# A change to a kernel

A Trainium2 kernel in Tile. Each change is traced through the code before it is run; then its result is given, and at the end why.

## The inputs

From the reference program:

~~~python
D_MODEL = 1024
BATCH = 1
SEQ = 1024
DEPTH = 2
GRID_W = 64
CTX_LEN = 256
HEAD_DIM = 64
N_Q_HEADS = 8
N_KV_HEADS = 2
Q_PER_KV = N_Q_HEADS // N_KV_HEADS
ATTN_WIDTH = N_Q_HEADS * HEAD_DIM
KV_WIDTH = N_KV_HEADS * HEAD_DIM
N_FOURIER_GROUPS = 8
FOURIER_GROUP_DIM = 64
FOURIER_WIDTH = N_FOURIER_GROUPS * FOURIER_GROUP_DIM
MIX_WIDTH = ATTN_WIDTH + FOURIER_WIDTH
IN_WIDTH = ATTN_WIDTH + 2 * KV_WIDTH + FOURIER_WIDTH
WINDOW = 128
BLOCK = 128
FFN_HIDDEN = -(-8 * D_MODEL // (3 * 256)) * 256
ROPE_THETA = 10000.0
ROPE_PAIRS_PER_AXIS = HEAD_DIM // 4
RMS_EPS = 1e-6
N_MOD = 6
NEG_INF = -1e30
kernel_name = 'hybrid_fourier_windowed_gqa_dit_block'
_drawn_inputs = setup_inputs
def setup_inputs(seed: int = 0) -> dict:
    key = jax.random.key(seed)
    ks = jax.random.split(key, 17)
    f32 = jnp.float32
    D = D_MODEL
    def nrm(k, shape, s):
        return jax.random.normal(k, shape, f32) * s
    return {
        'x': nrm(ks[0], (BATCH, SEQ, D), 1.0),
        'c': nrm(ks[1], (BATCH, D), 1.0),
        'ctx': nrm(ks[2], (BATCH, CTX_LEN, D), 1.0),
        'c_ctx': nrm(ks[3], (D,), 1.0),
        'w_ada': nrm(ks[4], (DEPTH, D, N_MOD * D), 0.5 * D ** -0.5),
        'b_ada': nrm(ks[5], (DEPTH, N_MOD * D), 0.02),
        'norm_pre_mix': 1.0 + nrm(ks[6], (DEPTH, D), 0.05),
        'norm_post_mix': 1.0 + nrm(ks[7], (DEPTH, D), 0.05),
        'norm_pre_ffn': 1.0 + nrm(ks[8], (DEPTH, D), 0.05),
        'norm_post_ffn': 1.0 + nrm(ks[9], (DEPTH, D), 0.05),
        'w_in': nrm(ks[10], (DEPTH, D, IN_WIDTH), D ** -0.5),
        'w_out': nrm(ks[11], (DEPTH, MIX_WIDTH, D), MIX_WIDTH ** -0.5),
        'w_fourier': nrm(ks[12], (DEPTH, N_FOURIER_GROUPS, FOURIER_GROUP_DIM, FOURIER_GROUP_DIM), FOURIER_GROUP_DIM ** -0.5),
        'sink': nrm(ks[13], (DEPTH, N_Q_HEADS), 0.5),
        'w_gate': nrm(ks[14], (DEPTH, D, FFN_HIDDEN), D ** -0.5),
        'w_up': nrm(ks[15], (DEPTH, D, FFN_HIDDEN), D ** -0.5),
        'w_down': nrm(ks[16], (DEPTH, FFN_HIDDEN, D), FFN_HIDDEN ** -0.5),
    }
def setup_inputs(seed=0):
    import zlib
    import numpy as np
    out = dict(_drawn_inputs(seed))
    spreads = {}
    factors = {'norm_pre_mix': 2.73, 'norm_post_mix': 2.752, 'norm_post_ffn': 2.807, 'sink': 64.0}
    for name, (base, spread) in spreads.items():
        noise = np.random.default_rng([zlib.crc32(name.encode()), seed]).standard_normal(out[name].shape)
        drawn = base * np.exp(spread * noise) if base else spread * noise
        out[name] = __import__('jax').numpy.asarray(drawn.astype(out[name].dtype))
    for name, factor in factors.items():
        out[name] = (out[name] * factor).astype(out[name].dtype)
    return out
~~~

## The kernel

This version passes the check below. Parts that the changes do not touch are left out, as marked.

~~~python
from itertools import chain
import numpy as np
import concourse.bacc as bacc
import concourse.bass as bass
import concourse.tile as tile
from concourse import mybir
from concourse.bass_utils import run_bass_kernel_spmd
F32 = mybir.dt.float32
F32R = mybir.dt.float32r
BF16 = mybir.dt.bfloat16
F16 = mybir.dt.float16
I32 = mybir.dt.int32
AF = mybir.ActivationFunctionType
ALU = mybir.AluOpType
AX = mybir.AxisListType
L = 2
P = 128
D = 1024
KD = D // P
S = 1024
C = 256
T = C + S
BW = 640
HD = 64
NB = S // P
HID = 2816
KH_ = HID // P
# ... lines 28 to 33 stand in the diff
def constants():
    f32 = np.float32
    c = np.zeros((P, NCONST), f32)
# ... lines 37 to 53 left out
    col = (pos % 64).astype(f32)
# ... lines 55 to 106 left out
def mix(*parts):
    live = [[g, 0, n] for g, n in parts]
    while live:
        p = min(live, key=lambda e: e[1] / e[2])
        c = next(p[0], StopIteration)
        if c is StopIteration:
            live.remove(p)
        else:
            p[1] += 1 if c is None else c
def run(*gens):
    for g in gens:
        for _ in g:
            pass
def steps(gen, n):
    for _ in range(n):
        next(gen, None)
def part(gen, n):
    for _ in range(n):
        if next(gen, StopIteration) is StopIteration:
            return
        yield
GRAIN = 0.6
ATT = (216, 184)
FILL = (160, 123)
def cost(m, k, w):
    return m * k * 3 * w / 2400
def units(gen, n):
    return part(gen, n), n
class Pair:
    def __init__(self, net, l, ctx, n, g, u, qs):
        self.net, self.nc, self.l, self.n, self.g, self.u, self.qs = net, net.nc, l, n, g, u, qs
        self.q0 = P * n if ctx else C + P * n
        self.k0, self.k1 = (0, 0) if ctx else (max(n - 1, 0), min(n + 2, NB))
        self.w = P * (self.k1 - self.k0)
        for blk in range(1 if ctx else (C + P * self.k1 - 1) // BW + 1):
# ... lines 142 to 145 left out
        self.su = net.sm.tile([P, 2], F32, tag="su", name="su")
        self.pp, self.pt, self.pv = [], [], None
    def score(self, h):
        net, nc, w, g, n = self.net, self.nc, self.w, self.g, self.n
# ... lines 150 to 164 left out
        sv = s[:, 511 - w:512 + C]
        hs = slice(h, h + 1)
        p = net.PP[net.npp % len(net.PP)][:, 0:w + C + 1]
        net.npp += 1
        self.pp.append(p[:, 1:])
# ... lines 170 to 177 stand in the diff
        n = min(2, len(self.kts) - 2 * j)
        for i in range(n):
            for h in range(2):
                o, k = 256 * i + P * h, P * (2 * j + i)
                nc.tensor.transpose(tp[:, o:o + P], self.pp[h][:, k:k + P], net.ident)
# ... lines 183 to 187 left out
    def value(self, j):
        net, nc = self.net, self.nc
        if j == 0:
            self.pv = net.ps.tile([P, 384], F32, tag="ps", name="pv")
        n, ph, pl = self.pt[j]
        for i in range(n):
            k = 2 * j + i
            for e, pt in enumerate((ph, pl)):
                nc.tensor.matmul(self.pv[:, 0:256], net.V[:, self.kts[k], self.g, :], pt[:, 256 * i:256 * i + 256],
                                 start=(k == 0 and e == 0), stop=(k == len(self.kts) - 1 and e == 1))
# ... lines 198 to 211 stand in the diff
        self.tc, self.nc, self.io = tc, tc.nc, io
        nc = self.nc
        (one, self.raw, self.w, self.tmp, self.rp, self.qsp, self.sm, self.sc, self.ps, *self.ar) = pools
        self.X = one.tile([P, KD, T], F32, name="X")
        self.arena = [None, None]
        self.new_arena(0)
        self.A = one.tile([P, 8 * BW + 4], F32, name="A")
# ... lines 219 to 221 left out
        self.rs = {}
        self.ready = set()
        self.PP = [self.A[:, 2560 + (BW + 1) * i:2560 + (BW + 1) * (i + 1)] for i in range(4)]
# ... lines 225 to 232 stand in the diff
        self.cT = one.tile([P, KD, 32], F32, name="cT")
        cin = one.tile([P, KD, 2], F32, name="cin")
        self.bada = one.tile([P, L, 48], F32, name="bada")
        self.gain = one.tile([P, L, 4, KD], F32, name="gain")
# ... lines 237 to 239 left out
        self.mod = [one.tile([P, 3, KD, 2, 2], F32, name=f"mod{l}") for l in range(L)]
        self.scl = [one.tile([P, 4, KD, 2], F32, name=f"scl{l}") for l in range(L)]
        self.fsc = [one.tile([P, 2, KD, 2], F32, name=f"fsc{l}") for l in range(L)]
        self.fpow = [one.tile([P, 2, 1], I32, name=f"fpow{l}") for l in range(L)]
# ... lines 244 to 253 stand in the diff
        nc.sync.dma_start(self.bada[:], io["bada"])
        sink = self.tmp.tile([P, L, 8], F32, tag="t", name="sink0")
        nc.sync.dma_start(sink[:], io["sink"])
        msk = self.tmp.tile([P, 2 * P], F32, tag="t", name="msk")
        nc.sync.dma_start(msk[:], io["const"][:, ML0:NCONST])
        self.ident = self.cst[:, ID0:ID0 + P]
        self.ones = self.cst[:, ON0:ON0 + P]
# ... lines 261 to 270 left out
        for i in range(3):
            row = slice(32 * i, 32 * i + 1)
            nc.vector.tensor_copy(self.sink[row], sink[row])
            if i < 2:
                nxt = slice(32 * i + 32, 32 * i + 33)
                part = self.tmp.tile([P, L, 8], BF16, tag="t", name="part")
# ... lines 277 to 283 left out
        self.H, g = self.arena[l % 2], self.new_arena(1 - l % 2)
# ... lines 285 to 289 left out
    def new_arena(self, i):
        self.arena[i] = self.ar[i].tile([P, 16 * BW], F32R, tag="arena", name=f"arena{i}")
        return self.arena[i]
    def both(self, arena, c0=0, c1=BW):
        return lambda k: tuple(arena[:, BW * (2 * k + i) + c0:BW * (2 * k + i) + c1] for i in range(2))
# ... lines 295 to 307 left out
            t = self.ps.tile([P, 512], F32, tag="ps", name="accn")
# ... lines 309 to 315 left out
    def weight(self, src, w=1024):
        nc = self.nc
        raw = self.raw.tile([P, 1024], F32, tag="raw", name="raw")
        nc.sync.dma_start(raw[:, 0:w], src)
        hi = self.w.tile([P, 1024], F32R, tag="w", name="hi")
        lo = self.w.tile([P, 1024], F32R, tag="w", name="lo")
        nc.scalar.copy(hi[:, 0:w], raw[:, 0:w])
        nc.vector.tensor_tensor(lo[:, 0:w], raw[:, 0:w], hi[:, 0:w].bitcast(F32), op=ALU.subtract)
        return hi, lo
    def power(self, out, bits, shift, top):
        nc, one, n = self.nc, float(1 << 23), bits.shape[1]
        e = self.pe[:, 0:n]
# ... lines 328 to 337 stand in the diff
        for j in range(2):
            nc.tensor.matmul(ps, self.ones, self.ss[:, j, a:b], start=(j == 0), stop=(j == 1))
        self.power(self.sp[l][:, :, a:b], ps.bitcast(I32), 24, 204)
    def load(self, l, i):
        raw = [self.raw.tile([P, 1024], F32, tag="raw", name="raw") for _ in range(2)]
        for j in range(2):
# ... lines 344 to 357 stand in the diff
            hi, lo = out(j)
# ... lines 359 to 366 stand in the diff
        parts(1, a22)
        yield
        nc.vector.tensor_tensor(a22, a21, a22, op=ALU.add)
        nc.vector.tensor_tensor(a21, a11, a21, op=ALU.subtract)
        nc.vector.tensor_tensor(a11, a22, a11, op=ALU.subtract)
        nc.vector.tensor_tensor(a12, a12, a11, op=ALU.subtract)
        parts(2, raw[0][:])
        yield
        parts(3, raw[1][:])
        yield
# ... lines 377 to 395 stand in the diff
                self.nc.sync.dma_start(tiles[j][:].rearrange("p (e n) -> p e n", e=2)[:, :, 0:n], self.copy(l, i, j, n))
        return [(tiles[j], 512 * c) for j, c in ((0, 0), (0, 1), (3, 0), (1, 0), (3, 1), (2, 0), (2, 1))]
    def gemm(self, jobs, x, n):
        t = 0
        for k in range(n):
            xh, xl = x(k)
            ks = slice(P * k, P * k + P)
            for parts, (hi, lo) in jobs:
                for i, (wt, xt) in enumerate(((hi, xh), (lo, xh), (hi, xl))):
                    for ps, a, b in parts:
                        self.nc.tensor.matmul(ps, wt[:, ks], xt[:, a:b],
                                              start=(k == 0 and i == 0), stop=(k == n - 1 and i == 2))
                        t += (b - a) / 2400
            if t > GRAIN and k < n - 1:
                yield t
                t = 0
        yield t
    def ada(self, l, units, ahead, spare):
# ... lines 414 to 416 left out
        def load():
            if todo:
                u, q = todo.pop(0)
                if spare:
                    raw = spare.pop(0)
                else:
                    raw = self.raw.tile([P, 1024], F32, tag="raw", name="wada")[:].rearrange("p (k n) -> p k n", k=2)
                self.loaded = nc.sync.dma_start(raw, self.io["wada0"][u, q].rearrange("p (k n) -> p k n", k=2))
                raws.append(raw)
        def finish(u, t):
            p2 = self.ps.tile([P, 8], F32, tag="ps", name="ada2")
# ... lines 428 to 441 left out
        for u in units:
            ps = self.ps.tile([P, 512], F32, tag="ps", name="ada")
            for q in range(4):
                load()
                raw = raws.pop(0)
# ... lines 447 to 457 left out
    def nj(self, l, a):
        return 1 if l == L - 1 and a > 0 else 2
    def factors(self, l, a, ks):
        nj = self.nj(l, a)
        nc, s, m = self.nc, self.scl[l][:, :, :, 0:nj], self.mod[l][:, a, ks, :, 0:nj]
        def gains(n):
            return self.gain[:, l, n, ks].unsqueeze(2).broadcast_to([P, ks.stop - ks.start, nj])
        if a == 0:
            nc.vector.scalar_tensor_tensor(s[:, 0, ks], m[:, :, 1], 1.0, gains(0), op0=ALU.add, op1=ALU.mult)
        elif a == 1:
            nc.vector.tensor_tensor(s[:, 1, ks], m[:, :, 0], gains(1), op=ALU.mult)
# ... lines 469 to 474 stand in the diff
        scl, sh = self.scl[l][:, 2, :, 0:nj], self.mod[l][:, 1, :, 1, 0:nj]
        m = self.sm.tile([P, 4], F32, tag="fm", name="fm")
        nc.vector.tensor_reduce(m[:, 0:1], scl, axis=AX.XY, op=ALU.max, apply_absolute_value=True)
# ... lines 478 to 495 stand in the diff
                c = [self.qsp.tile([P, 512], F32, tag="qs", name="c") for _ in range(nj)]
# ... lines 497 to 514 stand in the diff
        for k in range(KD):
            if k == 0:
                nc.scalar.activation(s[:, 0:w], src(k), AF.Square)
            else:
                t = self.tmp.tile([P, BW], F32, tag="t", name="sq")
# ... lines 520 to 524 left out
        ps = self.ps.tile([P, 8], F32, tag="ps", name="nps")
# ... lines 526 to 543 left out
        ps = self.sc.tile([P, 1024], F32, tag="sc", name="rps")
# ... lines 545 to 549 left out
    def xstats(self, a, b, key):
        return self.stats(lambda k: self.X[:, k, a:b], b - a, key)
    def scaled(self, l, which, a, b, key):
        yield
        yield
        r = self.spread(key, b - a)
        yield
# ... lines 557 to 566 stand in the diff
        for s0, s1, j in self.segs(a, b):
            c = slice(s0 - a, s1 - a)
            sh = self.mod[l][:, 0, k, 0, j:j + 1]
            self.nc.scalar.activation(hh[:, c], t[:, c], AF.Identity, bias=sh)
            self.nc.vector.scalar_tensor_tensor(hl[:, c], t[:, c], sh, hh[:, c].bitcast(F32),
                                                op0=ALU.add, op1=ALU.subtract)
    def operands(self, l, a, b):
# ... lines 574 to 580 stand in the diff
        yield
# ... lines 582 to 588 stand in the diff
            u = []
            for m in (k, k + KD // 2):
                t = self.tmp.tile([P, BW], F32, tag="t", name="hn")[:, 0:w]
                self.scale(scl, a, b, r, m, t)
                for s0, s1, j in self.segs(a, b):
# ... lines 594 to 600 left out
            nc.vector.tensor_tensor(one[:, 0:h], one[:, h:w], one[:, 0:h], op=ALU.subtract)
            nc.vector.tensor_tensor(one[:, h:w], two[:, h:w], one[:, h:w], op=ALU.subtract)
            parts(k, 3, one)
            nc.vector.tensor_tensor(two[:, h:w], two[:, h:w], one[:, 0:h], op=ALU.subtract)
# ... lines 605 to 621 stand in the diff
                done(k, a, b)
            yield
    def inproj(self, l, blk, order, narrow=False):
        b0, b1 = BW * blk, BW * blk + BW
        for mt in order:
            a = C if (l == 1 and blk == 0 and mt >= 2) else b0
            w = b1 - a
            wt = self.weight(self.io["win"][l, mt])
# ... lines 630 to 659 left out
                p2 = self.ps.tile([P, 512], F32, tag="ps", name="vps")
# ... lines 661 to 672 left out
        for s0, s1, j in self.segs(a, b):
# ... lines 674 to 686 left out
        q0 = P * n if ctx else C + P * n
        blk = q0 // BW
# ... lines 689 to 697 left out
    def attn(self, l, blocks):
        units = [(c, n, g, u) for c, n in blocks for g in range(2) for u in range(2)]
        qs = {}
        def prepare(i):
            if i < len(units) and units[i][3] == 0:
                qs[units[i][:3]] = self.queries(l, *units[i][:3])
        prepare(0)
        before = None
        for i, un in enumerate(units + [None]):
            pace = 4 if i < 2 else 1
            now = Pair(self, l, *un, qs[un[:3]]) if un else None
            if now:
                now.score(0)
                prepare(i + 1)
                yield pace
            if before:
                before.turn(0)
                yield pace
            if now:
                now.score(1)
                yield pace
            if before:
                for j in range(1, before.turns):
                    before.turn(j)
                    before.value(j - 1)
                    yield pace
                before.value(before.turns - 1)
                before.finish()
                yield pace
            before = now
    def split(self, hi, lo, src):
        self.nc.scalar.copy(hi, src)
        self.nc.vector.tensor_tensor(lo, src, hi.bitcast(F32), op=ALU.subtract)
    def fourier(self, l):
        nc, X, H = self.nc, self.X, self.both(self.H, 0, 512)
# ... lines 733 to 757 left out
        for i, c0 in ((0, CC0), (1, SS0)):
            ps = self.ps.tile([P, 512], F32, tag="ps", name="abps")
# ... lines 760 to 767 left out
                ps = self.ps.tile([P, 512], F32, tag="ps", name="v12")
# ... lines 769 to 773 left out
        wp = self.ps.tile([P, 8], F32, tag="ps", name="wps")
# ... lines 775 to 777 left out
        for odd in range(2):
            th, tl = self.weight(self.io["tabs"][odd])
            for p in range(4):
                ps = self.ps.tile([P, 512], F32, tag="ps", name="pq")
                for e in range(2):
                    vh, vl = H(2 * p + e)
                    for i in range(2):
                        vs = slice(256 * odd + P * i, 256 * odd + P * i + P)
                        tsl = slice(512 * e + 256 * i, 512 * e + 256 * i + 256)
                        for z, (a, b) in enumerate(((vh, th), (vh, tl), (vl, th))):
                            nc.tensor.matmul(ps[:, 256 * e:256 * e + 256], a[:, vs], b[:, tsl],
                                             start=(i == 0 and z == 0), stop=(i == 1 and z == 2))
                    if e == 0:
                        yield 0.65
# ... lines 792 to 802 stand in the diff
                z = 1 - odd
                nc.vector.tensor_tensor(u[:, 1023 - z:512:-2], cs[:, z:256], ps[:, 256 + z:512], op=ALU.add)
                if odd:
                    for c in range(C // P, T // P):
                        self.ready.add((l, c, 4 + p))
# ... lines 808 to 813 left out
        def first(p):
            ps = self.ps.tile([P, 512], F32, tag="ps", name="vc")
# ... lines 816 to 826 left out
            po = self.ps.tile([P, C], F32, tag="ps", name="fc")
# ... lines 828 to 837 left out
    def outproj(self, l, a, b, narrow=False):
# ... lines 839 to 842 left out
        for k in range(KD):
            self.split(*self.both(self.H, 0, w)(k), self.X[:, k, a:b])
        yield 0.1
        for m in range(KD):
            wt = self.weight(self.io["wout"][l, m])
# ... lines 848 to 873 stand in the diff
            product(three, 1, 1, True)
            nc.vector.tensor_tensor(C11, C11, three, op=ALU.add)
            yield
            product(one, 5, 6, False)
            nc.scalar.copy(C12, one)
# ... lines 879 to 887 left out
            if kind == 0:
                nc.scalar.activation(to[:, 1:4, 0:h], to[:, 1:4, 0:h], AF.Silu, scale=inv)
            else:
                nc.vector.scalar_tensor_tensor(to[:, 1:4, 0:h], to[:, 1:4, 0:h], inv, g[:, 1:4, 0:h],
                                               op0=ALU.mult, op1=ALU.mult)
            yield
# ... lines 894 to 929 stand in the diff
    def program(self):
        nc = self.nc
        A, B = (0, BW), (BW, T)
        for k in range(KD):
            nc.sync.dma_start(self.X[:, k, 0:BW], self.io["xin"][:, k, 0:BW])
        spare = [self.X[:, 2 * i:2 * i + 2, BW:BW + 512] for i in range(4)]
        spare += [self.A[:, 1024 * i:1024 * i + 1024].rearrange("p (k n) -> p k n", k=2) for i in range(5)]
        early = self.ada(0, range(4), (4, 12), spare)
# ... lines 938 to 941 left out
        pre = self.scaled(0, 0, *A, "A")
        ops = self.operands(0, *A)
# ... lines 944 to 953 left out
        work = self.ada(0, range(4, 12), (1,), [])
        next(work)
        first, side = iter(()), self.xstats(*B, "B")
        for l in range(L):
            last = l == L - 1
# ... lines 959 to 965 left out
            side = chain(side, self.scaled(l, 0, *B, "B"))
            if l == 0:
                mix((self.inproj(l, 0, (3, 4, 5)), cost(3, KD, BW)), (side, 10), (part(work, 2), 1))
            else:
                mix((self.inproj(l, 0, (1, 0, 2, 3, 4, 5)), cost(6, KD, BW - C)), (side, 14))
            blocks = [A, B] if l == 0 else [(C, C + 512), (C + 512, T)]
            w = blocks[0][1] - blocks[0][0]
            queries = [(False, n) for n in range(NB)]
            if l == 0:
# ... lines 975 to 1032 stand in the diff
    arrays = {**layout(inputs), **constants()}
    arrays = {n: np.ascontiguousarray(arrays[n]) for n in INS}
    nc = bacc.Bacc("TRN2", target_bir_lowering=False, num_devices=1, dynamic_dma_scratch_size=1024)
    io = {n: nc.dram_tensor("in_" + n, a.shape, mybir.dt.from_np(a.dtype), kind="ExternalInput").ap()
          for n, a in arrays.items()}
    io["out"] = nc.dram_tensor("out", (P, KD, S), F32, kind="ExternalOutput").ap()
# ... lines 1039 to 1044 left out
def build(tc, io):
    psum = bass.MemoryType.PSUM
    with (tc.tile_pool(name="one", bufs=1) as one, tc.tile_pool(name="raw", bufs=4) as raw,
          tc.tile_pool(name="w", bufs=8) as w, tc.tile_pool(name="ar0", bufs=1) as ar0,
          tc.tile_pool(name="ar1", bufs=1) as ar1, tc.tile_pool(name="tmp", bufs=5) as tmp, tc.tile_pool(name="rp", bufs=2) as rp,
          tc.tile_pool(name="qsp", bufs=2) as qsp, tc.tile_pool(name="sm", bufs=4) as sm,
          tc.tile_pool(name="sc", bufs=2, space=psum) as sc, tc.tile_pool(name="ps", bufs=4, space=psum) as ps):
        net = Net(tc, (one, raw, w, tmp, rp, qsp, sm, sc, ps, ar0, ar1), io)
        net.program()
~~~

## The check

Each version is built for the chip and then run in the instruction-level simulator with its race detector on. The run must end, and the outputs must be finite and agree with the reference within bounds. A version can fail by a data race, a semaphore race, a deadlock, NaN or inf, wrong values, a read of memory that it has not written, or a refusal by the build. The simulator fills memory that was never written with NaN and refuses most reads of bytes that still belong to an earlier tile. Tile gives a tile its slot at its first write; tiles of one tag take their slots in the order in which the code first writes them, while other ready work may be reordered; a deadlock over slots is found when the kernel is built.

## Change 1, to the kernel above

~~~diff
--- before.py
+++ after.py
@@ -28,6 +28,8 @@
 NP = KH_ // 2
 PAIRS = [(0, 4), (4, 8), (8, 11)]
 HB = BW // 2
+AHEAD = 4
+KEPT = 8
 EPS = 1e-6
 NEG = -1e30
 ID0, ON0, CC0, SS0, SEL0, ML0, MR0, NCONST = 0, 128, 256, 384, 512, 514, 642, 770
@@ -170,8 +172,8 @@
         nc.vector.tensor_reduce(self.ng[:, hs], sv, axis=AX.X, op=ALU.max, negate=True)
         nc.scalar.activation(p, sv, AF.Exp, bias=self.ng[:, hs], accum_out=self.su[:, hs])
         if h == 1:
-            self.rec = net.qsp.tile([P, P], F32, tag="rec", name="rec")
-            nc.vector.reciprocal(self.rec[:].rearrange("p (h d) -> p h d", h=2), self.su[:].unsqueeze(2).broadcast_to([P, 2, HD]))
+            self.out = net.qsp.tile([P, 2, P], F32, tag="pvl", name="pvl")
+            nc.vector.reciprocal(self.out[:, 0].rearrange("p (h d) -> p h d", h=2), self.su[:].unsqueeze(2).broadcast_to([P, 2, HD]))
     def turn(self, j):
         net, nc = self.net, self.nc
         tp = net.ps.tile([P, 512], F32, tag="ps", name="tp")
@@ -198,14 +200,14 @@
     def finish(self):
         net, nc, pv = self.net, self.nc, self.pv
         m = 2 * self.g + self.u
-        nc.tensor.transpose(pv[:, 256:384], self.rec[:], net.ident)
-        t = net.qsp.tile([P, P], F32, tag="pvl", name="pvl")
+        nc.tensor.transpose(pv[:, 256:384], self.out[:, 0], net.ident)
+        t = self.out[:, 1]
         for o in range(2):
             a, b = slice(HD * o, HD * o + HD), slice(HD - HD * o, P - HD * o)
             c = slice(P * o, P * o + P)
             nc.scalar.copy(t[a, :], pv[b, c])
             nc.vector.tensor_tensor(t[a, :], pv[a, c], t[a, :], op=ALU.add)
-        nc.vector.tensor_tensor(net.X[:, m, self.q0:self.q0 + P], t[:], pv[:, 256:384], op=ALU.mult)
+        nc.vector.tensor_tensor(net.X[:, m, self.q0:self.q0 + P], t, pv[:, 256:384], op=ALU.mult)
         net.ready.add((self.l, self.q0 // P, m))
 class Net:
     def __init__(self, tc, pools, io):
@@ -225,8 +227,8 @@
         self.COS, self.SIN = self.A[:, 0:S], self.A[:, S:2 * S]
         self.AB = self.A[:, 0:1024].rearrange("p (q c) -> p q c", q=4)
         self.ALT = self.A[:, 1024:1280]
-        self.GT = [self.A[:, 4 * HB * i:4 * HB * i + 4 * HB].rearrange("p (q n) -> p q n", q=4) for i in range(3)]
-        self.next = self.A[:, 12 * HB:12 * HB + 1024]
+        self.GT = [self.A[:, 4 * HB * i:4 * HB * i + 4 * HB].rearrange("p (q n) -> p q n", q=4) for i in range(4)]
+        self.Y = self.A[:, 0:8 * BW].rearrange("p (k n) -> p k n", k=KD)
         self.cst = one.tile([P, NCONST - 2 * P], F32, name="cst")
         self.bf = one.tile([P, 3 * P], BF16, name="bf")
         self.half = one.tile([P, KD, 2, 2], F32, name="half")
@@ -244,10 +246,16 @@
         self.sp = [one.tile([P, 2, 2 * NP], I32, name=f"sp{l}") for l in range(L)]
         self.pe = one.tile([P, 2 * NP], I32, name="pe")
         self.ss = one.tile([P, 2, 2 * NP], F32, name="ss")
+        self.dss = one.tile([P, KD * len(PAIRS)], F32, name="dss")
+        self.dmax = one.tile([P, 1], F32, name="dmax")
+        self.he = one.tile([P, 2, NP], I32, name="he")
+        self.dn = [one.tile([P, NP], F32, name=f"dn{i}") for i in range(2)]
+        self.dback = [one.tile([P, 2, 1], I32, name=f"dback{i}") for i in range(2)]
         self.inv = [one.tile([P, 2 * NP], F32, name=f"inv{l}") for l in range(L)]
         self.cs = tc.dram_tile([2, 2, 512], F32, name="cs")
         self.xs = tc.dram_tile([P, KD, T], F32, name="xs")
-        self.wc = tc.dram_tile([L, NP, 2, 4, P, 2048], F16, name="wc")
+        self.wc = tc.dram_tile([L, AHEAD, 2, 4, P, 2048], F16, name="wc")
+        self.hs = tc.dram_tile([2, NP, 2, P, 2 * BW], F16, name="hs")
         nc.sync.dma_start(cin[:], io["cin"])
         nc.sync.dma_start(self.cst[:], io["const"][:, 0:ML0])
         nc.sync.dma_start(self.gain[:], io["gain"])
@@ -328,10 +336,6 @@
         nc.vector.tensor_scalar(e, bits, shift, None, op0=ALU.logical_shift_right)
         nc.vector.tensor_scalar(out[:, 0], e, -one, top * one, op0=ALU.mult, op1=ALU.add)
         nc.vector.tensor_scalar(out[:, 1], e, one, (254 - top) * one, op0=ALU.mult, op1=ALU.add)
-    def squares(self, l, i, raw, keep):
-        for j in range(2):
-            junk = self.tmp.tile([P, 1024], BF16, tag="t", name="junk")[:] if keep else raw[j][:]
-            self.nc.scalar.activation(junk, raw[j][:], AF.Square, accum_out=self.ss[:, j, i:i + 1])
     def scales(self, l, a, b):
         nc = self.nc
         ps = self.ps.tile([P, 2 * NP], F32, tag="ps", name="wsum")[:, 0:b - a]
@@ -344,14 +348,18 @@
             self.nc.sync.dma_start(raw[j][:], self.io[("wgate", "wup")[i % 2]][l, i // 2 + NP * j])
         return raw
     def norms(self, l):
+        n = 2 * AHEAD
         for i in range(2 * NP):
-            self.squares(l, i, self.load(l, i), False)
+            raw = self.load(l, i)
+            for j in range(2):
+                self.nc.scalar.activation(raw[j][:], raw[j][:], AF.Square, accum_out=self.ss[:, j, i:i + 1])
+            if i + 1 in (n, 2 * NP):
+                self.scales(l, 0 if i < n else n, i + 1)
             yield 1
-        self.scales(l, 0, 2 * NP)
     WIDE = (1024, 512, 1024, 1024)
     def copy(self, l, i, j, n):
         return self.wc[l, i // 2, i % 2, j].rearrange("p (e n) -> p e n", e=2)[:, :, 0:n]
-    def sums(self, l, i, raw, out):
+    def sums(self, l, i, raw, out, keep):
         nc = self.nc
         s = self.sp[l][:, 0, i:i + 1].bitcast(F32)
         def parts(j, src):
@@ -359,8 +367,9 @@
             nc.scalar.activation(hi, src, AF.Copy, scale=s)
             nc.vector.scalar_tensor_tensor(lo, src, s, hi, op0=ALU.mult, op1=ALU.subtract)
             n = self.WIDE[j]
-            for e, part in enumerate((hi, lo)):
-                nc.sync.dma_start(self.copy(l, i, j, n)[:, e], part)
+            if keep:
+                for e, part in enumerate((hi, lo)):
+                    nc.sync.dma_start(self.copy(l, i, j, n)[:, e], part)
         q = slice(0, 512), slice(512, 1024)
         a11, a12, a21, a22 = raw[0][:, q[0]], raw[0][:, q[1]], raw[1][:, q[0]], raw[1][:, q[1]]
         parts(0, raw[0][:])
@@ -377,19 +386,14 @@
     def ahead(self, l):
         def out(j):
             return [self.tmp.tile([P, 1024], F16, tag="t", name="wa")[:, 0:self.WIDE[j]] for _ in range(2)]
-        for i in range(2 * NP):
-            raw = self.load(l, i)
-            self.squares(l, i, raw, True)
-            yield
-            self.scales(l, i, i + 1)
-            yield
-            yield from self.sums(l, i, raw, out)
-    def wino(self, l, i, fresh):
+        for i in range(2 * AHEAD):
+            yield from self.sums(l, i, self.load(l, i), out, True)
+    def wino(self, l, i):
         tiles = [self.w.tile([P, 2048], F16, tag="w", name="ww") for _ in range(4)]
         def out(j):
             return [tiles[j][:, 1024 * e:1024 * e + self.WIDE[j]] for e in range(2)]
-        if fresh:
-            run(self.sums(l, i, self.load(l, i), out))
+        if i >= 2 * AHEAD:
+            run(self.sums(l, i, self.load(l, i), out, False))
         else:
             for j in (0, 2, 3, 1):
                 n = self.WIDE[j]
@@ -469,6 +473,15 @@
         else:
             nc.vector.scalar_tensor_tensor(s[:, 2, ks], m[:, :, 0], 1.0, gains(2), op0=ALU.add, op1=ALU.mult)
             nc.vector.tensor_tensor(s[:, 3, ks], m[:, :, 1], gains(3), op=ALU.mult)
+    def highest(self, col):
+        nc = self.nc
+        m = self.sm.tile([P, 1], F32, tag="mx", name="hx")
+        ps = self.ps.tile([P, P], F32, tag="ps", name="fps")
+        nc.tensor.matmul(ps[0:1, :], col, self.ident, start=True, stop=True)
+        nc.vector.tensor_reduce(m[0:1, :], ps[0:1, :], axis=AX.X, op=ALU.max)
+        ps = self.ps.tile([P, 8], F32, tag="ps", name="fps")
+        nc.tensor.matmul(ps[:, 0:1], self.ones[0:1, :], m[0:1, :], start=True, stop=True)
+        return ps[:, 0:1]
     def ffn_scale(self, l):
         nc = self.nc
         nj = self.nj(l, 2)
@@ -478,18 +491,14 @@
         nc.vector.tensor_reduce(m[:, 1:2], sh, axis=AX.XY, op=ALU.max, apply_absolute_value=True)
         nc.vector.scalar_tensor_tensor(m[:, 2:3], m[:, 0:1], 32.0, m[:, 1:2], op0=ALU.mult, op1=ALU.add)
         nc.vector.tensor_scalar(m[:, 2:3], m[:, 2:3], 1e-30, None, op0=ALU.max)
-        ps = self.ps.tile([P, P], F32, tag="ps", name="fps")
-        nc.tensor.matmul(ps[0:1, :], m[:, 2:3], self.ident, start=True, stop=True)
-        nc.vector.tensor_reduce(m[0:1, 3:4], ps[0:1, :], axis=AX.X, op=ALU.max)
-        ps = self.ps.tile([P, 8], F32, tag="ps", name="fps")
-        nc.tensor.matmul(ps[:, 0:1], self.ones[0:1, :], m[0:1, 3:4], start=True, stop=True)
-        self.power(self.fpow[l], ps[:, 0:1].bitcast(I32), 23, 266)
+        ps = self.highest(m[:, 2:3])
+        self.power(self.fpow[l], ps.bitcast(I32), 23, 266)
         a, back = self.fpow[l][:, 0].bitcast(F32), self.fpow[l][:, 1].bitcast(F32)
         nc.vector.tensor_scalar(self.inv[l][:], self.sp[l][:, 1].bitcast(F32), back, None, op0=ALU.mult)
         for i, src in enumerate((scl, sh)):
             nc.vector.tensor_scalar(self.fsc[l][:, i, :, 0:nj], src, a, None, op0=ALU.mult)
     def modulation(self, l, parts):
-        nc, part, raw = self.nc, self.half, self.next
+        nc, part = self.nc, self.half
         for a in parts:
             nj = self.nj(l, a)
             for h in range(2):
@@ -497,18 +506,19 @@
                 for j in range(nj):
                     nc.sync.dma_start(c[j][:], self.cs[h, j].unsqueeze(0).broadcast_to([P, 512]))
                 for k in range(KD):
-                    nc.sync.dma_start(raw, self.io["wada"][l, a, h, k])
                     for w in range(2):
-                        b, src = 16 * a + 2 * k + w, raw[:, 512 * w:512 * w + 512]
+                        raw = self.tmp.tile([P, 512], F32, tag="t", name="wm")
+                        nc.sync.dma_start(raw[:], self.io["wada"][l, a, h, k][:, 512 * w:512 * w + 512])
+                        b = 16 * a + 2 * k + w
                         for j in range(nj):
-                            t = src if j == nj - 1 else self.tmp.tile([P, 512], F32, tag="t", name="junk")[:]
+                            t = raw if j == nj - 1 else self.tmp.tile([P, 512], F32, tag="t", name="junk")
                             to = (part[:, k] if h == 0 else self.mod[l][:, a, k])[:, w, j:j + 1]
                             start = self.bada[:, l, b:b + 1] if h == 0 else part[:, k, w, j:j + 1]
-                            nc.vector.tensor_tensor_reduce(out=t, in0=src, in1=c[j][:], scale=1.0, scalar=start,
+                            nc.vector.tensor_tensor_reduce(out=t[:], in0=raw[:], in1=c[j][:], scale=1.0, scalar=start,
                                                            op0=ALU.mult, op1=ALU.add, accum_out=to)
-                    if h == 1 and k == KD - 1:
-                        self.factors(l, a, slice(0, KD))
-                    yield 1
+                        if h == 1 and k == KD - 1 and w == 1:
+                            self.factors(l, a, slice(0, KD))
+                        yield 1
     def stats(self, src, w, key):
         nc = self.nc
         s = self.rp.tile([P, BW], F32, tag="r", name="ssq")
@@ -557,10 +567,11 @@
         for k in range(KD):
             self.scale(self.scl[l][:, 0], a, b, r, k, self.X[:, k, a:b])
             yield
-    def scale(self, scl, a, b, r, k, out):
+    def scale(self, scl, a, b, r, k, out, src=None):
+        src = self.X[:, k, a:b] if src is None else src
         for s0, s1, j in self.segs(a, b):
             c = slice(s0 - a, s1 - a)
-            self.nc.vector.scalar_tensor_tensor(out[:, c], self.X[:, k, s0:s1], scl[:, k, j:j + 1], r[:, c],
+            self.nc.vector.scalar_tensor_tensor(out[:, c], src[:, c], scl[:, k, j:j + 1], r[:, c],
                                                 op0=ALU.mult, op1=ALU.mult)
     def shifted(self, l, a, b, k, t, arena):
         hh, hl = self.both(arena)(k)
@@ -574,7 +585,7 @@
         for k in range(KD):
             self.shifted(l, a, b, k, self.X[:, k, a:b], self.arena[l % 2])
             yield 0.1
-    def prenorm(self, l, a, b, key):
+    def prenorm(self, l, a, b, key, G):
         nc, w, h = self.nc, b - a, (b - a) // 2
         scl, sh = self.fsc[l][:, 0], self.fsc[l][:, 1]
         r = self.spread(key, w)
@@ -582,7 +593,7 @@
         def parts(k, c, src):
             n = src.shape[1] // h
             src = src.rearrange("p (c n) -> p c n", c=n)
-            hi, lo = (self.G[:, k, e, c:c + n, 0:h] for e in range(2))
+            hi, lo = (G[:, k, e, c:c + n, 0:h] for e in range(2))
             nc.scalar.copy(hi, src)
             nc.vector.tensor_tensor(lo, src, hi, op=ALU.subtract)
         for k in range(KD // 2):
@@ -605,17 +616,18 @@
             nc.vector.tensor_tensor(two[:, 0:h], two[:, 0:h], two[:, h:w], op=ALU.subtract)
             parts(k, 5, two)
             yield
-    def postnorm(self, l, which, a, b, done=None, share=False):
+    def postnorm(self, l, which, a, b, done=None, share=False, y=None):
         nc = self.nc
         w = b - a
         src = self.io["xin"] if l == 0 and which == 0 else self.xs
         x = lambda k: self.X[:, k, a:b]
-        yield from self.stats(x, w, "post")
+        y = y or x
+        yield from self.stats(y, w, "post")
         r = self.spread("post", w)
         for k in range(KD):
             res = self.tmp.tile([P, BW], F32, tag="t", name="res")[:, 0:w]
             nc.sync.dma_start(res, src[:, k, a:b])
-            self.scale(self.scl[l][:, 1 + 2 * which], a, b, r, k, x(k))
+            self.scale(self.scl[l][:, 1 + 2 * which], a, b, r, k, x(k), y(k))
             eng = nc.gpsimd if share and k % 2 == 0 else nc.vector
             eng.tensor_tensor(x(k), res, x(k), op=ALU.add)
             if done:
@@ -792,11 +804,11 @@
                 u = X[:, 4 + p, C:T]
                 cs = ps[:, 0:256]
                 if not odd:
-                    t = self.qsp.tile([P, 256], F32, tag="pvl", name="pw")
+                    t = self.tmp.tile([P, 256], F32, tag="t", name="pw")
                     nc.vector.scalar_tensor_tensor(t[:], self.ALT, wcol[:, p, 0:1], cs, op0=ALU.mult, op1=ALU.add)
                     cs = t
                 else:
-                    t = self.qsp.tile([P, 256], F32, tag="pvl", name="pw")
+                    t = self.tmp.tile([P, 256], F32, tag="t", name="pw")
                     nc.scalar.copy(t[:], cs)
                     cs = t
                 nc.vector.tensor_tensor(u[:, odd:512:2], cs, ps[:, 256:512], op=ALU.subtract)
@@ -848,26 +860,31 @@
             for r0, r1, ps, parts in self.regions(w, narrow):
                 yield from self.gemm([(parts, wt)], self.both(self.H, r0), KD)
                 nc.scalar.copy(self.X[:, m, a + r0:a + r1], ps)
-    def ffn_up(self, l, a, b, ci, fresh):
-        nc, h = self.nc, (b - a) // 2
-        p0, p1 = PAIRS[ci]
-        mats = [(f, kind) for f in range(p0, p1) for kind in range(2)]
-        def matrix(f, kind):
-            ops = self.wino(l, 2 * f + kind, fresh)
-            inv = self.inv[l][:, 2 * f + kind:2 * f + kind + 1]
-            g = self.GT[f % 2]
-            to = (g if kind == 0 else self.GT[2])
+    def keep(self, f, blocks):
+        a, b = blocks[f // 4]
+        return [self.X[:, 2 * (f % 4) + e, a:b].bitcast(F16) for e in range(2)]
+    def ffn_up(self, l, blocks, seq):
+        nc, h = self.nc, (blocks[0][1] - blocks[0][0]) // 2
+        both = {}
+        def matrix(blk, f, kind):
+            i, G = 2 * f + kind, self.G[blk]
+            if f < AHEAD or (f, kind) not in both:
+                both[f, kind] = self.wino(l, i)
+            ops = both[f, kind]
+            inv = self.inv[l][:, i:i + 1]
+            j = f % 2 if f < AHEAD else blk
+            g, to = self.GT[j], self.GT[2 * kind + j]
             one = self.ps.tile([P, 512], F32, tag="ps", name="p1")[:, 0:h]
             rest = self.sc.tile([P, 1024], F32, tag="sc", name="p2")
             two, three = rest[:, 0:h], rest[:, 512:512 + h]
             def product(ps, a, c, start):
                 w, o = ops[a]
                 for k in range(KD // 2):
-                    for i, (e, x) in enumerate(((0, 0), (1, 0), (0, 1))):
+                    for t, (e, x) in enumerate(((0, 0), (1, 0), (0, 1))):
                         at = 1024 * e + o + P * k
-                        nc.tensor.matmul(ps, w[:, at:at + P], self.G[:, k, x, c, 0:h], start=(start and k + i == 0),
-                                         stop=(k == KD // 2 - 1 and i == 2), skip_group_check=True)
-            C21, C22, C11, C12 = (to[:, i, 0:h] for i in range(4))
+                        nc.tensor.matmul(ps, w[:, at:at + P], G[:, k, x, c, 0:h], start=(start and k + t == 0),
+                                         stop=(k == KD // 2 - 1 and t == 2), skip_group_check=True)
+            C21, C22, C11, C12 = (to[:, q, 0:h] for q in range(4))
             product(one, 0, 0, True)
             nc.scalar.copy(C11, one)
             yield
@@ -894,36 +911,102 @@
             product(one, 3, 5, False)
             if kind == 0:
                 nc.scalar.activation(C21, one, AF.Silu, scale=inv)
+                yield
+                return
+            nc.vector.scalar_tensor_tensor(C21, one, inv, g[:, 0, 0:h], op0=ALU.mult, op1=ALU.mult)
+            src = to[:, :, 0:h]
+            mx = self.sm.tile([P, 1], F32, tag="mx", name="hm")
+            sp = self.sm.tile([P, 1], I32, tag="sp", name="hp")
+            e = self.he[:, blk, f:f + 1]
+            nc.vector.tensor_reduce(mx[:], src, axis=AX.XY, op=ALU.max, apply_absolute_value=True)
+            nc.vector.tensor_scalar(mx[:], mx[:], 1e-30, None, op0=ALU.max)
+            nc.vector.tensor_scalar(e, mx[:].bitcast(I32), 23, None, op0=ALU.logical_shift_right)
+            nc.vector.tensor_scalar(sp[:], e, -float(1 << 23), 268.0 * (1 << 23), op0=ALU.mult, op1=ALU.add)
+            s = sp[:].bitcast(F32)
+            kept = blk == 0 and f < KEPT
+            if kept:
+                hi, lo = self.keep(f, blocks)
             else:
-                nc.vector.scalar_tensor_tensor(C21, one, inv, g[:, 0, 0:h], op0=ALU.mult, op1=ALU.mult)
-                src = to[:, :, 0:h].rearrange("p (s c) n -> p s c n", s=2)
-                i = 4 * BW * (f - p0)
-                dst = self.H[:, i:i + 4 * BW].rearrange("p (s e n) -> p s e n", s=2, e=2)[:, :, :, 0:2 * h]
-                hi, lo = (dst[:, :, e].rearrange("p s (c n) -> p s c n", c=2) for e in range(2))
-                self.split(hi, lo, src)
+                hi, lo = (self.tmp.tile([P, 4 * HB], F16, tag="t", name="hid")[:, 0:4 * h] for _ in range(2))
+            hv, lv = (v.rearrange("p (q n) -> p q n", q=4) for v in (hi, lo))
+            nc.scalar.activation(hv, src, AF.Copy, scale=s)
+            nc.vector.scalar_tensor_tensor(lv, src, s, hv, op0=ALU.mult, op1=ALU.subtract)
+            if not kept:
+                for part, v in enumerate((hi, lo)):
+                    nc.sync.dma_start(self.hs[blk, f, part, :, 0:4 * h], v)
             yield
         c = 12 * h / 2400
         before = None
-        for m in mats + [None]:
+        for m in seq + [None]:
             now = matrix(*m) if m else iter(())
             for who in (now, now, before, now, before, now, now):
                 if who is not None and next(who, 0) is None:
                     yield c
             before = now
-    def ffn_down(self, l, a, b, ci, first=0):
-        nc = self.nc
-        w = b - a
-        f0, f1 = (2 * p for p in PAIRS[ci])
-        n = f1 - f0
+    def down_norms(self, l):
+        ss = self.dss
+        n = 0
         for m in range(KD):
-            wt = self.weight(self.io["wdown"][l, m, :, P * f0:P * f1], P * n)
+            for p0, p1 in PAIRS:
+                raw = self.raw.tile([P, 1024], F32, tag="raw", name="raw")[:, 0:2 * P * (p1 - p0)]
+                self.nc.sync.dma_start(raw, self.io["wdown"][l, m, :, 2 * P * p0:2 * P * p1])
+                self.nc.scalar.activation(raw, raw, AF.Square, accum_out=ss[:, n:n + 1])
+                n += 1
+                yield 1
+        self.nc.vector.tensor_reduce(self.dmax[:], ss[:], axis=AX.X, op=ALU.max)
+    def down_scale(self, blk):
+        nc, r = self.nc, self.dn[blk]
+        one = float(1 << 23)
+        nc.vector.tensor_scalar(r[:].bitcast(I32), self.he[:, blk], one, -14 * one, op0=ALU.mult, op1=ALU.add)
+        m = self.sm.tile([P, 2], F32, tag="fm", name="dm")
+        nc.vector.tensor_reduce(m[:, 0:1], r[:], axis=AX.X, op=ALU.max)
+        nc.vector.scalar_tensor_tensor(m[:, 1:2], m[:, 0:1], m[:, 0:1], self.dmax[:], op0=ALU.mult, op1=ALU.mult)
+        nc.vector.tensor_scalar(m[:, 1:2], m[:, 1:2], 1e-30, None, op0=ALU.max)
+        self.power(self.dback[blk], self.highest(m[:, 1:2]).bitcast(I32), 24, 204)
+        nc.vector.tensor_scalar(r[:], r[:], self.dback[blk][:, 0].bitcast(F32), None, op0=ALU.mult)
+    def hidden(self, l, blocks):
+        w2 = 2 * (blocks[0][1] - blocks[0][0])
+        near, far = (self.ar[i].tile([P, 8, 2, 2 * BW], F16, tag="arena", name="hid") for i in (1 - l % 2, l % 2))
+        n = NP - KEPT
+        places = [[self.keep(f, blocks) for f in range(KEPT)] + [[near[:, i, e, 0:w2] for e in range(2)] for i in range(n)],
+                  [[near[:, n + i, e, 0:w2] for e in range(2)] for i in range(n)]
+                  + [[far[:, i, e, 0:w2] for e in range(2)] for i in range(KEPT)]]
+        for blk in range(2):
+            for f in range(KEPT if blk == 0 else 0, NP):
+                for e in range(2):
+                    self.nc.sync.dma_start(places[blk][f][e], self.hs[blk, f, e, :, 0:w2])
+        return places
+    def ffn_down(self, l, blk, places, c0, c1, dst):
+        nc, w = self.nc, c1 - c0
+        back = self.dback[blk][:, 1].bitcast(F32)
+        t = 0
+        for m in range(KD):
             ps, parts = self.psum(w)
-            yield from self.gemm([(parts, wt)], self.both(self.H, first, first + w), n)
-            acc = self.X[:, m, a:b]
-            if ci == 0:
-                nc.scalar.copy(acc, ps)
-            else:
-                nc.vector.tensor_tensor(acc, acc, ps, op=ALU.add)
+            for p0, p1 in PAIRS:
+                n = 2 * P * (p1 - p0)
+                raw = self.raw.tile([P, 1024], F32, tag="raw", name="raw")
+                nc.sync.dma_start(raw[:, 0:n], self.io["wdown"][l, m, :, 2 * P * p0:2 * P * p1])
+                wt = self.w.tile([P, 2, 1024], F16, tag="w", name="wd")
+                for f in range(p0, p1):
+                    c = slice(2 * P * (f - p0), 2 * P * (f - p0) + 2 * P)
+                    r = self.dn[blk][:, f:f + 1]
+                    nc.scalar.activation(wt[:, 0, c], raw[:, c], AF.Copy, scale=r)
+                    nc.vector.scalar_tensor_tensor(wt[:, 1, c], raw[:, c], r, wt[:, 0, c], op0=ALU.mult, op1=ALU.subtract)
+                for f in range(p0, p1):
+                    xs = [v.rearrange("p (s n) -> p s n", s=2)[:, :, c0:c1] for v in places[blk][f]]
+                    for s in range(2):
+                        k = slice(2 * P * (f - p0) + P * s, 2 * P * (f - p0) + P * s + P)
+                        for i, (e, x) in enumerate(((0, 0), (1, 0), (0, 1))):
+                            for out, u, v in parts:
+                                nc.tensor.matmul(out, wt[:, e, k], xs[x][:, s, u:v], start=(f + s + i == 0),
+                                                 stop=(f == NP - 1 and s == 1 and i == 2))
+                                t += (v - u) / 2400
+                    if t > GRAIN:
+                        yield t
+                        t = 0
+            nc.scalar.activation(dst(m), ps, AF.Copy, scale=back)
+            yield t
+            t = 0
     def rope_tables(self):
         self.nc.sync.dma_start(self.COS, self.io["rope"][:, 0])
         self.nc.sync.dma_start(self.SIN, self.io["rope"][:, 1])
@@ -975,58 +1058,56 @@
                 queries = [(True, 0), (True, 1)] + queries
             fill = chain(self.inproj(l, 0, (6, 7, 8, 9) if l == 0 else (9,)), self.operands(l, *B),
                          self.inproj(l, 1, range(10), True), self.fourier(l), self.outproj(l, *blocks[0], True))
-            mix((fill, FILL[l]), (self.attn(l, queries), ATT[l]), (work, 17),
-                (self.norms(l) if l == 0 else iter(()), 2 * NP))
-            self.G = self.ar[1 - l % 2].tile([P, 4 * 2 * 7 * HB], F16, tag="arena", name="ffn")[:].rearrange(
-                "p (k e c n) -> p k e c n", k=4, e=2, c=7)
+            early = chain(self.norms(l), self.ahead(l)) if l == 0 else iter(())
+            mix((fill, FILL[l]), (self.attn(l, queries), ATT[l]), (work, 17), (early, 2 * NP + 6 * AHEAD))
+            def operands(i):
+                return self.ar[i].tile([P, 4 * 2 * 7 * HB], F16, tag="arena", name="ffn")[:].rearrange(
+                    "p (k e c n) -> p k e c n", k=4, e=2, c=7)
             def spill(k, a, b):
                 nc.sync.dma_start(self.xs[:, k, a:b], self.X[:, k, a:b])
+            def done(k, a, b, last=last):
+                if last:
+                    nc.sync.dma_start(self.io["out"][:, k, a - C:b - C], self.X[:, k, a:b])
+                else:
+                    nc.sync.dma_start(self.xs[:, k, a:b], self.X[:, k, a:b])
+            self.G = [operands(1 - l % 2), None]
             self.ffn_scale(l)
             side = chain(self.postnorm(l, 0, *blocks[0], spill, share=True), self.xstats(*blocks[0], "A"),
-                         self.prenorm(l, *blocks[0], "A"))
+                         self.prenorm(l, *blocks[0], "A", self.G[0]))
             mix((self.outproj(l, *blocks[1]), cost(KD, KD, w)), (side, 27))
-            side = chain(self.postnorm(l, 0, *blocks[1], spill), self.xstats(*blocks[1], "B"))
+            self.G[1] = operands(l % 2)
+            side = chain(self.postnorm(l, 0, *blocks[1], spill), self.xstats(*blocks[1], "B"),
+                         self.prenorm(l, *blocks[1], "B", self.G[1]))
+            mod = lambda *parts: iter(()) if last else self.modulation(l + 1, parts)
+            one = 84 * w / 4800
+            seq = [(blk, f, kind) for blk in range(2) for f in range(AHEAD) for kind in range(2)]
+            seq += [(blk, f, kind) for f in range(AHEAD, NP - 1) for kind in range(2) for blk in range(2)]
+            seq += [(blk, NP - 1, kind) for blk in range(2) for kind in range(2)]
+            up = self.ffn_up(l, blocks, seq)
+            mix((part(up, 56 * AHEAD // 4), 14 * AHEAD * one / 7), (side, 27))
+            mix((up, one * (44 - 2 * AHEAD)), (self.down_norms(l), 24), (mod(0), 32))
+            self.down_scale(0)
+            places = self.hidden(l, blocks)
+            down = lambda blk, c0, c1, dst: (self.ffn_down(l, blk, places, c0, c1, dst), cost(KD, KH_, c1 - c0))
+            first = lambda m: self.Y[:, m, 0:w]
+            (a0, b0), (a1, b1) = blocks
+            norm = self.postnorm(l, 1, a0, b0, done, y=first)
             if not last:
-                work = self.modulation(l + 1, range(3))
-            for i, b in enumerate(blocks):
-                def done(k, a, b, last=last):
-                    if last:
-                        nc.sync.dma_start(self.io["out"][:, k, a - C:b - C], self.X[:, k, a:b])
-                    else:
-                        nc.sync.dma_start(self.xs[:, k, a:b], self.X[:, k, a:b])
-                def up(c):
-                    return self.ffn_up(l, *b, c, i == 0 and l == 0), 2 * (PAIRS[c][1] - PAIRS[c][0]) * 84 * w / 4800
-                def down(c):
-                    return self.ffn_down(l, *b, c), cost(KD, 2 * (PAIRS[c][1] - PAIRS[c][0]), w)
-                pre = self.ahead(l + 1) if i == 1 and not last else iter(())
-                mod = (2, 8, 2, 8, 2, 8) if i == 0 else (2, 4, 2, 4, 2, 4)
-                each = lambda n: (part(pre, n), n)
-                mix(up(0), (side, 13), each(26), units(work, mod[0]))
-                mix(down(0), units(work, mod[1]), each(14))
-                mix(up(1), units(work, mod[2]), each(26))
-                mix(down(1), units(work, mod[3]), each(14))
-                if i == 0:
-                    mix(up(2), units(work, mod[4]))
-                    side = self.prenorm(l, *blocks[1], "B")
-                else:
-                    side = iter(()) if last else chain(self.xstats(*A, "A"), self.scaled(l + 1, 0, *A, "A"))
-                    mix(up(2), (side, 14), each(20), units(work, mod[4]))
-                    if not last:
-                        self.new_arena((l + 1) % 2)
-                    side = iter(()) if last else self.operands(l + 1, *A)
-                if last and i == 1:
-                    break
-                mix(down(2), (side, 8 if i == 0 else 0.7), units(work, mod[5]), each(14))
-                side = self.postnorm(l, 1, *b, done, share=i == 1)
-            if last:
+                mix(down(0, 0, w, first), (self.norms(l + 1), 2 * NP), (mod(1), 32))
+                self.down_scale(1)
+                side = chain(norm, self.xstats(*A, "A"), self.scaled(l + 1, 0, *A, "A"))
+                mix(down(1, 0, w, lambda m: self.X[:, m, a1:b1]), (side, 30), (self.ahead(l + 1), 6 * AHEAD), (mod(2), 32))
+                self.new_arena((l + 1) % 2)
+                run(self.operands(l + 1, *A))
+                first, side = self.postnorm(l, 1, a1, b1, done, share=True), self.xstats(*B, "B")
+            else:
+                mix(down(0, 0, w, first))
+                self.down_scale(1)
                 h = w // 2
-                a, m, b = b[0], b[0] + h, b[1]
-                run(self.ffn_down(l, a, m, 2))
-                mix((self.ffn_down(l, m, b, 2, h), cost(KD, 6, h)), (self.postnorm(l, 1, a, m, done), 14))
-                run(self.postnorm(l, 1, m, b, done, share=True))
-            else:
-                run(work, pre)
-                first, side = side, self.xstats(*B, "B")
+                m = a1 + h
+                mix(down(1, 0, h, lambda k: self.X[:, k, a1:m]), (norm, 13))
+                mix(down(1, h, w, lambda k: self.X[:, k, m:b1]), (self.postnorm(l, 1, a1, m, done), 14))
+                run(self.postnorm(l, 1, m, b1, done, share=True))
 INS = ["xin", "cin", "cvec", "wada0", "wada", "bada", "gain", "win", "wout", "wgate", "wup", "wdown", "wfour", "sink",
        "const", "rope", "tabs", "alt"]
 def kernel(**inputs):
~~~

### Trace

1. Hunks in order.
   - Constants: `AHEAD = 4`, `KEPT = 8`.
   - Pair: tag `rec` goes; `pvl` becomes [P, 2, P].
   - Views of `A`: four `GT`, and `Y` over 8*BW; `next` goes.
   - New small tiles `dss`, `dmax`, `he`, `dn`, `dback`; `wc` shrinks; DRAM `hs` is new.
   - `norms`, `sums`, `ahead`, `wino`: copies kept only for the first 8 matrices.
   - `highest` is factored out; `modulation` stages through tmp.
   - `scale` and `postnorm` take another source; `prenorm` takes `G`; `pw` moves to tmp.
   - `ffn_up` covers both blocks and writes hidden values as F16 to `X` or `hs`.
   - `down_norms`, `down_scale`, `hidden`, `ffn_down` are new or rewritten.
   - `program` is reordered, with `self.G[0]` and `self.G[1]` in the two arenas.

2. Space. `rec` returns 1024 bytes; `pvl` was already 1024 wide because of `pw`. New one-off tiles need roughly 0.4 KiB, and tags `mx` and `sp` take 128 bytes each (four slots padded to 32 bytes). `hid` in tmp is 1280*2 = 2560 bytes, equal to BW floats. `wd` is 4096, like `hi`. The arena `hid` is 8*2*1280*2 = 40960, equal to 16*BW*4. Growth is nil.

3. `A`. `GT[3]` ends at 16*320 = 5120 and `Y` at 5120, within 5124. `Y` is written by `ffn_down` block 0, after every `GT` read in code order. It is read by `norm` before the next layer. That closes.

4. Does `keep` overwrite live `X`? For f = 0..3 it uses `X[:, 2*(f%4)+e, a:b]` of block 0. Block 0's `prenorm` ended in the earlier mix, and `spill` stored the residual in `xs`. For f = 4..7 it uses block 1's columns, first reached in the second mix, after block 1's `side` has ended. A slot holds w floats, so 2w halves, equal to 4h. Closed by the end of the first mix.

5. Exponents. `sp` has exponent 268-he, so the hidden maximum lands in 2^14..2^15, inside F16. `dn` has exponent he-14; the product of the two scales is 2^(141-he) * 2^(he-141) = 1. `power(..., 24, 204)` gives exponents 204-e and 50+e, which are inverse. `he` is per partition, the same hidden unit as the partition of `raw`. Values agree.

6. Places. Block 0 has 8 kept plus near 0..2, which is 11. Block 1 has near 3..5 plus far 0..7, which is 11. `near` and `far` are first written after all reads of `G[0]` and `G[1]` are traced. The order q = C21, C22, C11, C12 maps to s = q // 2 as before. `start=(f + s + i == 0)` fires once per output part.

7. Weight tiles. For f >= 4 the set of 4 serves block 0 and then block 1. A new set is taken while `before` holds the other: 8 of 8 slots. At f = 10 both kinds are held, 8 slots, and (1, 9, 1) has ended before (0, 10, 1) begins. No cycle there.

8. `GT`. For f < 4, j = f % 2; for f >= 4, j = blk. `GT[0]` is rewritten by (0, 5, 0) after (0, 4, 1) has ended, since (1, 4, 1) stands between them. Fine.

9. Early chain. `norms` scales columns 0..7 at i = 7 and 8..21 at i = 21; `ahead(0)` follows in the chain. `sums` holds two of four `raw` slots across yields, beside `ada` and `weight`. How many `ada` holds at a yield is in left-out lines, so no finding rests on it.

10. Who writes `G[1]` before its first read? The writer is `prenorm(l, *blocks[1], "B", self.G[1])`, the last generator of `side`, in `mix((part(up, 56 * AHEAD // 4), 14 * AHEAD * one / 7), (side, 27))`. Does `part(up, 56)` stay inside block 0?

11. Count `up`. Each round runs `(now, now, before, now, before, now, now)`. In round 1 `before` is None, so it gives at most 5 yields. Each later round gives at most 7. Block 0's f < 4 entries are 4*2 = 8 matrices, so eight rounds give at most 5 + 7*7 = 54. The cost confirms seven products per matrix: 7*12h/2400 = 84w/4800 = `one`. Steps 55 and 56 belong to round 9, whose `now` is `matrix(1, 0, 0)`. So the part does enter block 1.

12. What do those two steps read? `G = self.G[blk]` is `G[1]`. The first step runs `wino` and then `product(one, 0, 0, True)`. That multiplies by `G[:, k, x, c, 0:h]` for k = 0..3 and x = 0, 1 at c = 0. It therefore needs the c = 0 piece of every k, including k = 3, which `parts` writes in the last trip of `prenorm`'s loop.

13. Has `side` got that far? `part` yields None, so `mix` adds 1 per step. For layer 0, w = 640, `one` = 11.2 and the weight is 8*11.2 = 89.6. Step 55 is chosen at 54/89.6 = 0.603, once `side` exceeds 0.603*27 = 16.3, which is 17 steps. Step 56 is at 0.614*27 = 16.6, again 17 steps.

14. Count `side`. `postnorm` yields 8 in its loop plus those of `stats`; `xstats` is `stats` again. `prenorm` yields once after `spread` and at least once per k, so at least 5. That is at least 13 plus two runs of `stats`, whose yields are left out. The chain `xstats` plus `scaled` is weighted 14, and `scaled` visibly yields 3 + 8 = 11, which points to about 3 for `stats`. The total is then at least 19, and the weight 27 points higher. At 17 of 19 only k = 0 and 1 have been written; with a longer `side`, fewer. `side` would have ended only if the total were 17 or less.

15. Consequence. Dependencies follow trace order: a matmul traced ahead of the write of k = 3 gets no wait on that write; the later write merely waits on the read. `G[1]` lies in `ar[l % 2]`, whose former tile was the arena holding `H`. Bytes for later k are still that tile's, or not yet written under the new one. TensorE takes its operands regardless. Layer 1 has weight 71.7, so 54/71.7*27 = 20.3, or 21 steps, which is less exposed; layer 0 comes first.

16. Remaining places, briefly. `modulation` takes one or two tmp tiles within a step, and its `c` tiles match two `qs` slots. `highest` gives the same two matmuls as before. `pvl` half 0 is read by the transpose and half 1 is written separately. `postnorm`'s `y` is bound when the generator is made, so reassigning `first` is harmless.

17. Weighing. Arithmetic, space and slot order close; slot pressure in the early chain stays unproven. The overrun of `part(up, 56)` into block 1 is certain. Its reading `G[1]` before `prenorm` has filled it depends on the length of `side`, and the weights make `side` too long to have ended. The forecast is a read of bytes in `G[1]` not yet written, in layer 0 at the first product of `matrix(1, 0, 0)`.

Verdict before the run: it reads memory that it has not written, or goes out of bounds (chance of passing: 17 in 100).

### Result

The version read memory that it had not written, or went out of bounds.

~~~text
RuntimeError: Attempt to read data for sbuf tensor ffn_6071 (id: 582) accessed memory that's potentially conflicting with
  - arena0_89 (line 299, 
~~~

## Trying a fix

Steps 11 to 15 found this fault. `ffn_6071` is `self.G[1]`, made by `operands(l % 2)`; `arena0_89` is the earlier tile of `ar[0]`, so this is layer 0. The message is cut after line 299. `part(up, ...)` must stop at 54.

~~~diff
--- before.py
+++ after.py
@@ -1085,5 +1085,6 @@
             seq += [(blk, NP - 1, kind) for blk in range(2) for kind in range(2)]
             up = self.ffn_up(l, blocks, seq)
-            mix((part(up, 56 * AHEAD // 4), 14 * AHEAD * one / 7), (side, 27))
+            lead = 14 * AHEAD - 2
+            mix((part(up, lead), lead * one / 7), (side, 27))
             mix((up, one * (44 - 2 * AHEAD)), (self.down_norms(l), 24), (mod(0), 32))
             self.down_scale(0)
~~~

Eight rounds give 5 + 7*7 = 54 steps, so `part` stops at the last yield of round 8. `mix` then drains `side`, and every piece of `G[1]` is written before `matrix(1, 0, 0)` is traced. This takes seven yields per matrix, which the cost supports though some lines are left out. No space is added. A second fault could still lie hidden, most likely over `raw` or `tmp` slots, but the counts that are printed fit. Chance of passing: 77 in 100.

The patched version passed the check.

The run confirms that 54 steps keep block 1's first product behind `prenorm` and that no second fault appears in the simulator; the patched version was not run on a chip. The patch cures the fault and gives up the two steps of `matrix(1, 0, 0)` beside `side`. A smaller count would also keep the read behind the write, since `mix` drains `side` in any case; 54 is the largest that stops before `matrix(1, 0, 0)`. That each matrix yields seven times was read partly through left-out lines. No other printed `part` call hands one block's operands to another.

## Why change 1 failed

A read that is issued ahead of its write gets no wait on that write, so it finds whatever the slot holds, here the earlier tile's bytes. The code gives the order, and the message names the earlier tile.

Before the change, block 1's `prenorm` was the `side` of `mix(down(2), ...)`. That `mix` ended only when `side` was empty, and only then did block 1's first `up(0)` start.

On a chip (not run) the matmul would take stale bytes as operands and give wrong values, since no wait follows from a write issued later.

The trace in hindsight. The forecast was right, by the real cause. Steps 10 to 15 decided it, and the counts in steps 11 and 13 hold. Step 14 rested on left-out yields in `stats` and guessed "about 3" from the weight 14; the failing run settles that `side` had not ended. Step 15's earlier tile is borne out by the message. Step 9 left slot pressure in the early chain open; the patched version keeps that chain and passes, so it builds.

To carry over. When a change advances a consumer generator by a fixed step count beside the generator that writes its operands, count the yields with the pipeline's shorter first round, and check that each counted step reads only operands whose writes come earlier in the trace.
